# A change to a kernel

A Trainium2 kernel in raw Bass. Each change is traced through the code before it is run; then its result is given, and at the end why.

## The inputs

From the reference program:

~~~python
D_MODEL = 1024
BATCH = 1
SEQ = 256
DEPTH = 2
N_MEM = 256
XA_HEADS = 4
XA_HD = D_MODEL // XA_HEADS
W_A = D_MODEL
H_A = 8
HD_A = W_A // H_A
CONV_A = 4
C_RG = 8.0
W_B = D_MODEL // 2
POOL_WINDOWS = (2, 4, 8, 16)
G_B = len(POOL_WINDOWS)
HD_B = W_B // G_B
IN_AB = 2 * W_A + W_B
OUT_AB = W_A + W_B
CONV_C = 31
D_FF = 3 * D_MODEL
CONV_F = 3
EPS = 1e-6
N_EVEN = (DEPTH + 1) // 2
N_ODD = DEPTH // 2
DEPTH_2 = 1
HEAD_DIM = 64
BLOCK = 128
DIL_PATTERNS = ((128, 1), (512, 4), (2048, 16))
N_DIL_GROUPS = 3
DIL_HEADS_PER_GROUP = 8
DIL_HEADS = N_DIL_GROUPS * DIL_HEADS_PER_GROUP
DIL_WIDTH = DIL_HEADS * HEAD_DIM
DIL_MERGED = DIL_HEADS_PER_GROUP * HEAD_DIM
SWA_WINDOW = 128
SWA_Q_HEADS = 16
SWA_KV_HEADS = 2
SWA_Q_WIDTH = SWA_Q_HEADS * HEAD_DIM
SWA_KV_WIDTH = SWA_KV_HEADS * HEAD_DIM
IN_WIDTHS = (DIL_WIDTH, DIL_WIDTH, DIL_WIDTH, SWA_Q_WIDTH, SWA_KV_WIDTH, SWA_KV_WIDTH, D_MODEL, D_MODEL)
IN_WIDTH = sum(IN_WIDTHS)
MOE_GROUPS = 4
EXPERTS_PER_GROUP = 8
def setup_inputs(seed=0):
    out = dict(first_inputs(seed))
    for name, value in second_inputs(seed + 1).items():
        if name != "x":
            out[name + "_2"] = value
    return out
def setup_inputs(seed=0):
    import zlib
    import numpy as np
    out = dict(_drawn_inputs(seed))
    spreads = {}
    factors = {'a_gate_x_b': 8.0,
     'a_gate_a_b': 8.0,
     'c_norm': 8.501,
     'c_b_pw1': 14.597,
     'c_ln_b': 7.907,
     'c_b_pw2': 2.7,
     'xa_norm': 8.0,
     'xa_mem_norm': 6.512,
     'f_dw_b': 8.106,
     'b_group_2': 8.0,
     'b_router_2': 2.939,
     'c_dw_b': 8.0,
     'c_ln_g': 3.129}
    for name, (base, spread) in spreads.items():
        noise = np.random.default_rng([zlib.crc32(name.encode()), seed]).standard_normal(out[name].shape)
        drawn = base * np.exp(spread * noise) if base else spread * noise
        out[name] = __import__('jax').numpy.asarray(drawn.astype(out[name].dtype))
    for name, factor in factors.items():
        out[name] = (out[name] * factor).astype(out[name].dtype)
    return out
~~~

## The kernel

This version passes the check below. Parts that the changes do not touch are left out, as marked.

~~~python
from contextlib import ExitStack, contextmanager
import numpy as np
import concourse.bass as bass
from concourse import mybir
F32 = mybir.dt.float32
F32R = mybir.dt.float32r
ACT = mybir.ActivationFunctionType
ALU = mybir.AluOpType
AX = mybir.AxisListType
P = 128
T = 256
TT = T // P
# ... lines 13 to 34 left out
AHEAD = 3
# ... lines 36 to 110 left out
MAP = [("raw", 48), ("wh", 16), ("wl", 16), ("x", 8), ("ah", 8), ("al", 8), ("mh", 8), ("ml", 8),
       ("yh", 12), ("yl", 12), ("arena", 46), ("konst", 6.5), ("cols", 3.25), ("tmp", 7), ("memr", 1)]
# ... lines 113 to 116 left out
def glu_slab(base, J, kind, j):
    if kind == "d":
        return base + (6 + 3 * j if j <= J - 3 else 3 * J - (J - j))
# ... lines 120 to 150 left out
def ffn0(name):
    return FJ * int(name[-1])
# ... lines 153 to 164 left out
        self.eng, self.chain, self.count, self.last, self.before = eng, chain, {}, None, []
    def done(self, ins, sem=None):
        sem = self.chain if sem is None else sem
        if self.last is not None:
            self.before = self.before[-1:] + [(self.last, self.count[self.last.name])]
        ins.then_inc(sem, 1)
        base, k = self.count.get(sem.name, (None, 0))
        self.count[sem.name] = (base, k + 1)
        self.last = sem
    def fence(self, back=0):
        if self.last is not None:
            sem, (base, k) = self.before[-back] if back else (self.last, self.count[self.last.name])
            self.eng.wait_ge(sem, k if base is None else base + k)
# ... lines 178 to 180 left out
        before = {s.name: self.count.get(s.name, (None, 0))[1] for s in raised}
# ... lines 182 to 191 left out
def program(nc, stream, cols_in, konst_in, masks_in, x_in, mem_in, router_in, out):
    ctx = ExitStack()
    with ctx:
# ... lines 195 to 198 left out
        def S(name):
            if name not in sems:
                sems[name] = ctx.enter_context(nc.semaphore(name))
            return sems[name]
# ... lines 203 to 211 left out
        yh = sb("yh", "yh", 0, [P, 12, T], F32R)
        yl = sb("yl", "yl", 0, [P, 12, T], F32R)
# ... lines 214 to 229 left out
        shifted0 = sb("shifted0", "yh", 0, [P, EARLY_C, TURNS, T + CONV_C - TURNS + 1])
# ... lines 231 to 235 left out
        hid = sb("hid", "arena", 31, [P, 2, T])
# ... lines 237 to 259 left out
        ring_y = sb("ring_y", "yh", 0, [P, 6, SLAB])
# ... lines 261 to 373 left out
        def glu_steps(J):
            trips = (J - 6) // 4
# ... lines 376 to 467 left out
        def _(act):
            A = Program(act, S("scalar_chain"))
            def split(s):
                if s.base >= S0["moe"] or unsplit(s.base):
                    return
                wait_raw(act, s)
                if S0["v1"] <= s.base < S0["v1"] + SPLIT:
                    wait_slab(act, s + -(SPLIT + CW))
                elif S0["q0"] <= s.base < S0["q0"] + SPLIT:
                    wait_slab(act, s + -(SPLIT + 12))
                elif s.base >= S0["gk"] + SPLIT:
                    wait_slab(act, s + -SPLIT)
                A.done(act.activation(wh[:, s.base % SPLIT, :], raw[:, slot_of(s.base), :], ACT.Copy), w_hi)
# ... lines 481 to 520 left out
                    wait_emptied(act, USE0["abin"] + 4 + h)
                    A.done(act.activation(xr[:, h, :], z[:, 8 + h, :], ACT.Identity, bias=col("a_conv_b", h),
                                          scale=col("a_conv_w", h * CONV_A + CONV_A - 1)), S("xr_first"))
                if 8 <= n < 12:
                    mem_hi(0, 2 * n - 16)
                    mem_hi(0, 2 * n - 15)
                if n >= 14:
                    gelu(n - 14)
            act.wait_ge(S("decay"), 1)
            act.wait_ge(S("pooled"), 4)
            for n in range(4):
                split(At(gate_slab(n) + AHEAD))
                if n == 0:
                    gelu(6)
                    gelu(7)
                for h in (2 * n, 2 * n + 1):
                    u = USE0["gk"] + 5 * n + h % 2
                    act.wait_ge(S("gate_products"), h + 1)
                    if h >= 2:
                        act.wait_ge(S("root_in"), h - 1)
                    A.fence()
                    A.done(act.activation(t[h % 2][:], pw[u % 4][:, 0:T], ACT.Tanh, bias=hbx[:, h:h + 1], scale=0.5))
                    A.done(act.activation(t[2 + h % 2][:], pw[u % 4][:, T:2 * T], ACT.Tanh, bias=hba[:, h:h + 1],
                                          scale=0.5), empty_a)
                    A.fence()
                    A.done(act.activation(a_t[:, h, :], t[2 + h % 2][:], ACT.Exp, bias=n4sp[:, h:h + 1],
                                          scale=n4sp[:, h:h + 1]))
                    A.done(act.activation(z[:, 8 + h, :], t[2 + h % 2][:], ACT.Tanh, bias=p4sp[:, h:h + 1],
                                          scale=p4sp[:, h:h + 1]), S("gates_through"))
                    split(At(k0_slab(h) + AHEAD))
            split(At(S0["v0"] + AHEAD))
            act.wait_ge(S("root_in"), 8)
            A.done(act.activation(z[:, 8:16, :], z[:, 8:16, :], ACT.Sqrt, scale=0.25), S("root"))
            for n in range(8):
                if n < 7:
                    split(At(S0["v0"] + n + 1 + AHEAD))
            for n in range(8):
                split(At(S0["about"] + n + AHEAD))
            act.dma_start(masks[:], masks_in).then_inc(S("masks_in"), 16)
            def row_splits(phase):
                for n in range(dict(PHASES)[phase]):
                    split(At(S0[phase] + n + AHEAD))
            def x_exp(l, h):
                for qt in range(TT):
                    r = 2 * h + qt
                    act.wait_ge(S("cross_max"), 2 * XH * l + r + 1)
                    A.done(act.activation(prob[:, h % 2, qt, :], acc[1 + r % 3][:, 0:T], ACT.Exp,
                                          bias=nmax[:, qt:qt + 1], accum_out=den[:, qt:qt + 1]), S("cross_scalar"))
            def x_turned(l, h):
                for qt in range(TT):
                    act.wait_ge(mm_done, x_count(X_PE, l, "turn", h, qt))
                    b = pw[(USE0[f"x{l}"] + x_bank("turn", h) + qt) % 4][:, 0:T]
                    A.done(act.activation(pt[:, h % 2, :, qt * P:qt * P + P], b.rearrange("p (a q) -> p a q", a=TT),
                                          ACT.Copy), empty_a)
            def x_high(l, h):
                act.wait_ge(mm_done, x_count(X_PE, l, "mix", h))
                b = pw[(USE0[f"x{l}"] + x_bank("mix", h)) % 4][:, :]
                A.done(act.activation(yh[:, 2 * h:2 * h + 2, :], b.rearrange("p (a q) -> p a q", a=2), ACT.Copy),
                       S("cross_scalar"))
            def cross(l):
                for n in range(KC):
                    split(At(S0[f"q{l}"] + n + AHEAD))
                    for c in range(2 * n - 8, 2 * n - 6) if l == 0 and n >= 4 else ():
                        mem_hi(1, c)
                    if n == 6:
                        x_exp(l, 0)
                x_exp(l, 1)
                x_turned(l, 0)
                x_exp(l, 2)
                x_high(l, 0)
                x_turned(l, 1)
                x_exp(l, 3)
                x_high(l, 1)
                x_turned(l, 2)
                x_turned(l, 3)
                x_high(l, 2)
                x_high(l, 3)
            def glu(name, J):
                base = S0[name]
                def step(j, i=None):
# ... lines 601 to 614 stand in the diff
                raised = {w_hi: 12, S("ffn_hid_hi"): 4, S("ffn_act"): 4}
                with A.loop(trips, raised, S("ffn_hid_hi")) as i:
                    for j in range(4, 8):
                        step(j, i)
                for j in range(rest, J):
                    step(j)
                for n in range(2):
                    split(At(base + 3 * J - 2 + n + AHEAD))
            for n in range(8, 12):
                split(At(S0["about"] + n + AHEAD))
            squares(x, lambda c: wait_new_x(act, "about", c), "xa_norm0")
            act.dma_start(mem1[:], mem_in).then_inc(S("mem_again"), 16)
            cross(0)
            row_splits("wo0")
            squares(x, lambda c: wait_new_x(act, "wo0", c), "f_norm0")
            glu("f0", FJ)
            squares(x, lambda c: wait_new_x(act, "f0", c), "c_norm")
            def glu_tanh(c):
                wait_emptied(act, USE0["pw1"] + 2 * c + 1)
                tb = t[2 * (c % 2) + 1][:]
                A.done(act.activation(tb, tb, ACT.Tanh, bias=hbc[:, c:c + 1], scale=0.5), S("glu_tanh"))
            for n in range(24):
                split(At(S0["pw1"] + n + AHEAD))
                if n % 2 == 0 and 2 <= n <= 16:
                    glu_tanh(n // 2 - 1)
            for n in range(4):
                split(At(S0["v1"] + n))
            for c in range(KC):
                wait_slab(act, At(S0["cw"] + c))
                A.done(act.activation(cv[:, c, :], conv_acc(c)[:, 0:T], ACT.Identity, bias=col("c_dw_b", c)),
                       S("conv_out"))
            split(At(S0["v1"] + 4))
            for c in range(KC):
                act.wait_ge(S("ln_centred"), c + 1)
                A.done(act.activation(sq[:, c, :], cv[:, c, :], ACT.Square), sq_ready)
            split(At(S0["v1"] + 5))
            split(At(S0["v1"] + 6))
            for c in range(KC):
                act.wait_ge(S("ln_scaled"), c + 1)
                A.done(act.activation(cv[:, c, :], cv[:, c, :], ACT.Silu, bias=col("c_ln_b", c),
                                      scale=col("c_ln_g", c)))
                A.fence()
                A.done(act.activation(yh[:, c, :], cv[:, c, :], ACT.Copy), S("ln_hi"))
                if c % 2 == 1:
                    split(At(S0["v1"] + 7 + c // 2))
            row_splits("pw2")
            squares(x, lambda c: wait_new_x(act, "pw2", c), "xa_norm1")
            cross(1)
            row_splits("wo1")
            squares(x, lambda c: wait_new_x(act, "wo1", c), "f_norm1")
            glu("f1", FJ)
            act.wait_ge(S("gain_squares"), 1)
            squares(x, lambda c: wait_new_x(act, "f1", c), "both")
            for n in range(46):
                split(At(S0["win"] + n + AHEAD))
            def turned_out2(m, g):
                act.wait_ge(S("a2_turned"), before(m) + g + 1)
                if before(m) + g >= 2:
                    act.wait_ge(S("a2_mixed"), before(m) + g - 1)
                for e in range(2):
                    A.done(act.activation(pt2[:, tile_no(m, g, e), :], turn_bank(m, e)[:, 0:3 * P], ACT.Copy), S("a2_pt"))
            def exps(m, qt):
                act.wait_ge(S("a2_max"), 2 * m + qt + 1)
                for e in range(2):
                    s_ap, n = sc[:, m % 2, e, 0:groups(m), keys_of(qt)], 2 * qt + e
                    A.done(act.activation(s_ap, s_ap, ACT.Exp, bias=nmax4[:, n:n + 1], accum_out=den4[:, n:n + 1]),
                           S("a2_exp"))
            def ahead2(m, k):
                for phase, n in FILLS[m][k:k + 1]:
                    split(At(S0[phase] + n + AHEAD))
            gates_taken = 0
            for m in range(NH + 1):
                ahead2(m, 0)
                if m < NH:
                    if m >= 4:
                        if m > 4:
                            turned_out2(m - 1, 0)
                        exps(m, 0)
                        exps(m, 1)
                        act.wait_ge(S("a2_sink"), m - 3)
# ... lines 695 to 720 left out
                if m >= 1:
                    act.wait_ge(S("a2_mixed"), before(m))
                    A.done(act.activation(yh[:, m - 1, :], pw[2][:, 0:T], ACT.Copy), S("attn2_hi"))
            act.dma_start(rk[:], router_in).then_inc(S("router_in"), 16)
            for c in range(KC):
                act.wait_ge(S("mixed"), c + 1)
                A.done(act.activation(yh[:, c, :], gt[:, c, :], ACT.Copy, scale=0.5), S("mixed_hi"))
# ... lines 728 to 775 left out
                A.done(act.activation(silu[:], pw[0][:, :], ACT.Silu), S("silu"))
            for j in range(4):
                gather_out(At(j))
            moe_schedule(A, {S("expert_out_hi"): 8, S("hidden_turned_out"): 4, S("gathered_out"): 8,
                             S("slots_turned_out"): 4, S("silu"): 4}, S("silu"), period)
            last = PAIRS_E - 1
            y_hi(last - 1, None, 0)
            y_hi(last - 1, None, 1)
            turned_out(At(last))
            y_hi(last, None, 0)
            y_hi(last, None, 1)
            act.wait_ge(S("overflow_known"), 1)
            over = act.value_load(overflow[0:1, 0:1], min_val=0, max_val=1)
            with act.If(over > 0):
                with act.Fori(0, NE) as i:
                    act.wait_ge(S("dense_products"), i + 1)
                    for q in range(TT):
                        act.activation(dense_silu[:, q, :], pw[2 * q][:, :], ACT.Silu, scale=rcol[:, q:q + 1]) \
                            .then_inc(S("dense_silu"), 1)
                    act.wait_ge(S("dense_turns"), i + 1)
                    for n in range(2):
                        act.activation(dense_turned[:, 2 * n:2 * n + 2, :],
                                       pw[n][:, :].rearrange("p (c t) -> p c t", c=2), ACT.Copy) \
                            .then_inc(S("dense_turned"), 1)
            squares(x, lambda c: wait_new_x(act, "moe", c))
        @block.gpsimd
        def _(pool):
            G = Program(pool, S("pool_chain"))
            def split(s):
                if s.base >= S0["moe"] or unsplit(s.base) or split_no(s.base) % 2 == 0:
                    return
                pool.wait_ge(w_hi, s.of(lambda n: split_no(n) + 1))
                G.done(pool.tensor_tensor(wl[:, s.base % SPLIT, :], raw[:, slot_of(s.base), :],
                                          wh[:, s.base % SPLIT, :].bitcast(F32), ALU.subtract), w_lo_p)
            def splits(s, n):
                for k in range(n):
                    split(At(s + k + AHEAD))
            def rstd(name, dst=rcol, src=ms):
                pool.wait_ge(ms_ready, NORMS[name] + 1)
                G.fence()
                G.done(pool.tensor_tensor(dst, src, mhalf, ALU.pow), rstd_ready)
            pool.wait_ge(S("constants"), 1)
            rstd("ab")
            pool.wait_ge(S("mem_in"), 32)
            for n in range(20):
                if n + AHEAD >= 20:
                    split(At(S0["abin"] + n + AHEAD))
                if n == 4:
                    rstd("mem")
                if n in (7, 10, 13, 16):
                    g = (n - 7) // 3
                    wait_emptied(pool, USE0["abin"] + g)
                    src = z[:, 16 + g, :]
                    for j in range(g + 1):
                        d, dst = 1 << j, t[2 + j % 2][:]
                        G.fence()
                        G.done(pool.tensor_copy(dst[:, 0:d], src[:, 0:d]))
                        G.done(pool.tensor_tensor(dst[:, d:T], src[:, d:T], src[:, 0:T - d], ALU.add))
                        src = dst
                    G.fence()
                    G.done(pool.tensor_tensor(src, src, inv[:, g, :], ALU.mult))
                    G.fence()
                    G.done(pool.tensor_tensor(z[:, 16 + g, :], src, z[:, 16 + g, :], ALU.subtract), S("pooled"))
            splits(S0["gk"], 12)
            splits(S0["v0"], 8)
            splits(S0["about"], 12)
            for n in range(KC):
                split(At(S0["q0"] + n + AHEAD))
                if n == 1:
                    rstd("xa0")
                if n == 3:
                    pool.wait_ge(S("mem_again"), 16)
                    pool.wait_ge(rstd_b_ready, NORMS["mem"] + 1)
                for c in range(2 * n - 6, 2 * n - 4) if 3 <= n < 7 else ():
                    G.done(pool.tensor_tensor(mem1[:, c, :], mem1[:, c, :], mem_rstd[:], ALU.mult),
                           S("mem_normed"))
            splits(S0["wo0"], 8)
            def glu(name, J):
                base = S0[name]
                def step(j, i=None):
# ... lines 856 to 870 stand in the diff
                with G.loop(trips, {w_lo_p: 6, S("ffn_hid_lo"): 4}, S("ffn_hid_lo")) as i:
                    for j in range(4, 8):
                        step(j, i)
                for j in range(rest, J):
                    step(j)
                splits(base + 3 * J - 2, 2)
            glu("f0", FJ)
            for n in range(24):
                split(At(S0["pw1"] + n + AHEAD))
                if n == 1:
                    rstd("c")
            for n in range(6):
                split(At(S0["v1"] + n))
            rstd("ln")
            for n in range(6, 8 + AHEAD):
                split(At(S0["v1"] + n))
            splits(S0["pw2"], 8)
            splits(S0["q1"], 2)
            rstd("xa1")
            splits(S0["q1"] + 2, 14)
            glu("f1", FJ)
            splits(S0["win"], 2)
            rstd("mix")
            rstd("final", r_final, ms_final)
            splits(S0["win"] + 2, 60 + 20)
            rstd("moe")
            rstd("out")
        @block.vector
        def _(dve):
            V = Program(dve, S("vector_chain"))
            def split(s):
                if s.base >= S0["moe"] or unsplit(s.base) or split_no(s.base) % 2 == 1:
                    return
                dve.wait_ge(w_hi, s.of(lambda n: split_no(n) + 1))
                V.done(dve.tensor_tensor(wl[:, s.base % SPLIT, :], raw[:, slot_of(s.base), :],
                                         wh[:, s.base % SPLIT, :].bitcast(F32), ALU.subtract), w_lo_v)
            def splits(s, n):
                for k in range(n):
                    split(At(s + k + AHEAD))
            def norm_parts(name, bank=0):
                dve.wait_ge(stat_full, NORMS[name] + 1)
                V.fence()
                V.done(dve.tensor_scalar(parts_of(name), acc[bank][:, 0:T], 1.0 / (32 * D),
                                         0.0 if name == "mix" else EPS / P, ALU.mult, ALU.add),
                       parts_ready)
            def norm_mean(name, bank=0):
                dve.wait_ge(col_full, NORMS[name] + 1)
                V.done(dve.tensor_copy(ms, acc[bank][:, 0:TT]), ms_ready)
            def norm_diag(name, r=rcol):
                dve.wait_ge(rstd_ready, NORMS[name] + 1)
                V.fence()
                for q in range(TT):
                    V.done(dve.tensor_scalar(diag[:, q, :], ident[:], r[:, q:q + 1], None, ALU.mult), diag_ready)
            def norm_spread(name, dst, bank=0):
                norm_diag(name)
                norm_take(name, dst, bank)
            def norm_take(name, dst, bank=0):
                dve.wait_ge(bc_full, spread_no(name))
                V.fence()
                V.done(dve.tensor_copy(dst, acc[bank][:, T:2 * T]), rstd_b_ready)
                V.fence()
            def pair_lo_parts(pair, gain):
                for c in range(KC):
                    dve.wait_ge(pair_hi, KC * PAIRS[pair] + c + 1)
                    V.done(dve.scalar_tensor_tensor(al[:, c, :], x[:, c, :], gain_of(gain, c),
                                                    ah[:, c, :].bitcast(F32), ALU.mult, ALU.subtract), pair_lo)
            def take_sums(phase, bias=None):
                for c in range(KC):
                    if phase != "moe":
                        wait_acc(dve, phase, c)
                    if c == 0:
                        V.fence()
                    if bias is None:
                        ins = dve.tensor_tensor(x[:, c, :], acc_of(c), x[:, c, :], ALU.add)
                    else:
                        ins = dve.scalar_tensor_tensor(x[:, c, :], acc_of(c), col(bias, c), x[:, c, :],
                                                       ALU.add, ALU.add)
                    V.done(ins, acc_out)
            def col_out(name, n, dst, scale=None, by=None, slab=None):
                u = USE0[name] + n
                wait_slab(dve, At(S0[name] + (n if slab is None else slab)))
# ... lines 952 to 999 left out
            def mem_lo(l, c):
                dve.wait_ge(S("m_hi"), KC * l + c + 1)
                src = mem1 if l else mem
                V.done(dve.scalar_tensor_tensor(ml[:, c, :], src[:, c, :], col(f"mem_norm{l}", c),
                                                mh[:, c, :].bitcast(F32), ALU.mult, ALU.subtract), S("m_lo"))
# ... lines 1005 to 1066 left out
                root_input(2 * n + 1)
                split(At(k0_slab(2 * n + 1) + AHEAD))
                slab_out(k0_slab(2 * n + 1), u + 4, k_t[:, 2 * n + 1, :])
            split(At(S0["v0"] + AHEAD))
            for n in range(8):
                if n < 7:
                    split(At(S0["v0"] + n + 1 + AHEAD))
                dve.wait_ge(S("root"), 1)
                V.fence()
                V.done(dve.tensor_tensor(xr[:, n, :], xr[:, n, :], z[:, 8 + n, :], ALU.mult))
                V.fence()
                V.done(dve.tensor_tensor_scan(z[:, 8 + n, :], a_t[:, n, :], xr[:, n, :], 0.0, ALU.mult, ALU.add))
                V.fence()
                dve.wait_ge(S("gate_gelu"), n + 1)
                V.done(dve.tensor_tensor(xr[:, n, :], z[:, 8 + n, :], z[:, n, :], ALU.mult), S("ya_ready"))
                if n == 4:
                    v0_out(0)
            v0_out(1)
            splits(S0["about"], 12)
            take_sums("about")
            def values_out(name, half):
                wait_slab(dve, At(S0[name] + 4 * half + 3))
                for q in range(TT):
                    u = USE0[name] + 2 * half + q
                    V.done(dve.tensor_copy(v_m[:, q, half * 512:half * 512 + 512], pw[u % 4][:, :]), empty_v)
            def x_max(l, h):
                for qt in range(TT):
                    r = 2 * h + qt
                    dve.wait_ge(mm_done, x_count(X_PE, l, "score", h, qt))
                    V.fence()
                    V.done(dve.tensor_reduce(nmax[:, qt:qt + 1], acc[1 + r % 3][:, 0:T], AX.X, ALU.max, negate=True),
                           S("cross_max"))
            def x_scale(l, h):
                for qt in range(TT):
                    dve.wait_ge(S("cross_scalar"), x_count(X_ACT, l, "exp", h, qt))
                    V.done(dve.reciprocal(rec[:, qt:qt + 1], den[:, qt:qt + 1]))
                    V.fence()
                    V.done(dve.tensor_scalar(prob[:, h % 2, qt, :], prob[:, h % 2, qt, :], rec[:, qt:qt + 1], None,
                                             ALU.mult), S("cross_prob"))
            def x_low(l, h):
                dve.wait_ge(S("cross_scalar"), x_count(X_ACT, l, "high", h))
                b = pw[(USE0[f"x{l}"] + x_bank("mix", h)) % 4][:, :]
                V.done(dve.tensor_tensor(yl[:, 2 * h:2 * h + 2, :], b.rearrange("p (a q) -> p a q", a=2),
                                         yh[:, 2 * h:2 * h + 2, :].bitcast(F32), ALU.subtract), empty_v)
            def queries(l):
                for n in range(8):
                    if n == 2:
                        norm_diag(f"xa{l}")
                    split(At(S0[f"q{l}"] + n + AHEAD))
                    if n == 1:
                        norm_parts(f"xa{l}")
                        norm_mean(f"xa{l}")
                    if n == 2:
                        norm_take(f"xa{l}", rstd_b[:])
                        for k in range(3):
                            col_out(f"q{l}", k, q_t[:, k, :], 1.0 / 16, rstd_b[:])
                    elif n > 2:
                        col_out(f"q{l}", n, q_t[:, n, :], 1.0 / 16, rstd_b[:])
                    if n == 5:
                        x_max(l, 0)
                    if n == 6:
                        x_scale(l, 0)
                x_max(l, 1)
                x_scale(l, 1)
                x_max(l, 2)
                x_scale(l, 2)
                x_low(l, 0)
                x_max(l, 3)
                x_scale(l, 3)
                x_low(l, 1)
                x_low(l, 2)
                x_low(l, 3)
            def glu(name, J):
                base, l = S0[name], name[-1]
                def step(j, i=None):
                    st, st4 = (12, 4) if i is not None else (0, 0)
                    g = At(glu_slab(base, J, "g", j), st, i)
                    jj = At(j, st4, i)
                    u = USE0[name] + 2 * j
                    if j == 1:
# ... lines 1147 to 1155 stand in the diff
                        norm_mean(name)
# ... lines 1157 to 1163 stand in the diff
                    V.fence()
                    V.done(dve.tensor_tensor(gpad[:, j % 2, 2:T + 2], pw[(USE0[name] + 2 * j) % 4][:, 0:T],
                                             rstd_b[:], ALU.mult), empty_v)
                    for k in range(CONV_F):
                        w = col(f"f_dw_w{l}", j * CONV_F + CONV_F - 1 - k, 4 * CONV_F, i)
                        V.fence()
                        if k == 0:
                            V.done(dve.tensor_scalar(cf[:, j % 2, :], gpad[:, j % 2, 2:T + 2], w,
                                                     col(f"f_dw_b{l}", j, 4, i), ALU.mult, ALU.add))
                        else:
                            V.done(dve.scalar_tensor_tensor(cf[:, j % 2, :], gpad[:, j % 2, 2 - k:T + 2 - k], w,
                                                            cf[:, j % 2, :], ALU.mult, ALU.add),
                                   S("ffn_conv") if k == CONV_F - 1 else None)
                def up(j, jj, s, u):
                    wait_slab(dve, s)
                    if j >= 2:
                        dve.wait_ge(S("ffn_hid_lo"), (jj + -1).of(lambda n: n + ffn0(name)))
                    V.fence()
                    V.done(dve.tensor_tensor(uf[:, j % 2, :], pw[u % 4][:, 0:T], rstd_b[:], ALU.mult), empty_v)
                    V.fence()
                    dve.wait_ge(S("ffn_act"), (jj + 1).of(lambda n: n + ffn0(name)))
                    V.done(dve.tensor_tensor(hid[:, j % 2, :], cf[:, j % 2, :], uf[:, j % 2, :], ALU.mult),
                           S("ffn_hidden"))
                V.fence()
                V.done(dve.memset(gpad[:, :, 0:2], 0.0))
                trips, rest = glu_steps(J)
                for j in range(4):
                    step(j)
                raised = {w_lo_v: 6, S("ffn_hidden"): 4, empty_v: 8, S("ffn_conv"): 4, S("vector_chain"): 8}
                last = w_lo_v if glu_slab(base, J, "u", 7) % 2 == 0 else S("ffn_hidden")
                with V.loop(trips, raised, last) as i:
                    for j in range(4, 8):
                        step(j, i)
                for j in range(rest, J):
                    step(j)
                splits(base + 3 * J - 2, 2)
            pair_lo_parts("q0", "xa_norm0")
            queries(0)
            for n in range(KC):
                split(At(S0["wo0"] + n + AHEAD))
                if n < 4:
                    mem_lo(1, 2 * n)
                    mem_lo(1, 2 * n + 1)
            take_sums("wo0")
            pair_lo_parts("f0", "f_norm0")
            glu("f0", FJ)
            take_sums("f0")
            pair_lo_parts("pw1", "c_norm")
            V.fence()
            V.done(dve.memset(hpad[:, :, T + CONV_C - 1:], 0.0))
            V.done(dve.memset(hpad[:, :, 0:CONV_C - 1], 0.0), S("conv_padding"))
            for n in range(24):
                if n == 2:
                    norm_diag("c")
                split(At(S0["pw1"] + n + AHEAD))
                if n == 1:
                    norm_parts("c")
                    norm_mean("c")
                if n == 2:
                    norm_take("c", rstd_b[:])
                if 2 <= n < 18:
                    for k in ([0, 1, 2] if n == 2 else [n] if n < 16 else []):
                        c, ta, tb = k // 2, t[2 * (k // 2 % 2)][:], t[2 * (k // 2 % 2) + 1][:]
                        V.fence()
                        col_out("pw1", k, tb if k % 2 else ta, by=rstd_b[:])
                        if k % 2:
                            dve.wait_ge(S("glu_tanh"), c + 1)
                            V.done(dve.tensor_scalar(tb, tb, 0.5, 0.5, ALU.mult, ALU.add))
                            V.fence()
                            V.done(dve.scalar_tensor_tensor(hpad[:, c, CONV_C - 1:T + CONV_C - 1], ta, col("c_b_pw1", c), tb,
                                                            ALU.add, ALU.mult), S("glu_out"))
                if n >= 16:
                    col_out("k1", n - 16, k_t[:, n - 16, :])
            split(At(S0["v1"]))
            split(At(S0["v1"] + 2))
            dve.wait_ge(S("ln_mean"), 1)
            for c in range(KC):
                V.done(dve.scalar_tensor_tensor(cv[:, c, :], acc[0][:, 0:T], -1.0 / D, cv[:, c, :],
                                                ALU.mult, ALU.add), S("ln_centred"))
            split(At(S0["v1"] + 4))
# ... lines 1244 to 1252 left out
            for c in range(KC):
                dve.wait_ge(S("ln_hi"), c + 1)
                V.done(dve.tensor_tensor(yl[:, c, :], cv[:, c, :], yh[:, c, :].bitcast(F32), ALU.subtract),
# ... lines 1256 to 1274 left out
            for n in range(46):
# ... lines 1276 to 1295 left out
                for k in ([0, 1, 2] if n == 2 else [n] if n > 2 else []):
# ... lines 1297 to 1310 left out
                    elif k == 44:
                        col_out("win", 38, k2[:, 12, :], by=rstd_b[:], slab=44)
# ... lines 1313 to 1354 left out
            def mix_lo(m):
                dve.wait_ge(S("attn2_hi"), m + 1)
                V.done(dve.tensor_tensor(yl[:, m, :], pw[2][:, 0:T], yh[:, m, :].bitcast(F32), ALU.subtract),
# ... lines 1358 to 1414 left out
            for c in range(KC):
                dve.wait_ge(S("mixed_hi"), c + 1)
                V.done(dve.scalar_tensor_tensor(yl[:, c, :], gt[:, c, :], 0.5, yh[:, c, :].bitcast(F32),
                                                ALU.mult, ALU.subtract), S("mixed_lo"))
# ... lines 1419 to 1440 left out
            def h_by_token_lo(j):
                dve.wait_ge(S("h_turned_hi"), j + 1)
                q, w = j // 2, slice(512 * (j % 2), 512 * (j % 2) + 512)
                V.done(dve.scalar_tensor_tensor(htok_lo[:, q, w], pw[j][:, :], rcol[:, q:q + 1],
                                                htok_hi[:, q, w].bitcast(F32), ALU.mult, ALU.subtract),
# ... lines 1446 to 1462 left out
            each(lambda q: dve.tensor_tensor(gap(q), m2(q), m1(q), ALU.subtract), S("expert_gap"))
# ... lines 1464 to 1498 left out
            def y_lo(pp, h):
                dve.wait_ge(S("expert_out_hi"), pp.of(lambda n: 2 * n + h + 1))
                w = slice(512 * h, 512 * h + 512)
                V.done(dve.tensor_tensor(ye_lo[:, w], pw[2 + h][:, :], ye_hi[:, w].bitcast(F32), ALU.subtract),
# ... lines 1503 to 1555 left out
        def _(pe):
# ... lines 1557 to 1643 left out
            def row_slab(s, k, first, last):
                wait_split(pe, s)
                for n in range(KC):
                    ins = tile3(acc_of(n), s, n, yh[:, k, :], yl[:, k, :], first and n % 2 == 0, last,
# ... lines 1648 to 1761 left out
            def glu(name, J):
# ... lines 1763 to 1769 left out
                def row(j, jj, s, last=False):
                    pe.wait_ge(S("ffn_hid_lo"), (jj + 1).of(lambda n: n + ffn0(name)))
                    row_slab(s, j % 4, j == 0, last)
                def step(j, i=None):
                    st, st4 = (12, 4) if i is not None else (0, 0)
                    g, jj = At(glu_slab(base, J, "g", j), st, i), At(j, st4, i)
# ... lines 1776 to 1788 left out
                trips, rest = glu_steps(J)
# ... lines 1790 to 1794 left out
                for j in range(rest, J):
                    step(j)
                for j in (J - 2, J - 1):
                    row(j, At(j), At(glu_slab(base, J, "d", j)), last=(j == J - 1))
# ... lines 1799 to 2183 left out
def _glu_slabs(g, u, d, J):
    out = np.empty((3 * J, P, SLAB), np.float32)
    for j in range(J):
        out[glu_slab(0, J, "g", j)] = g[j]
        out[glu_slab(0, J, "u", j)] = u[j]
        out[glu_slab(0, J, "d", j)] = d[j]
# ... lines 2190 to 2285 left out
~~~

## The check

Each version is built for the chip and then run in the instruction-level simulator with its race detector on. The run must end, and the outputs must be finite and agree with the reference within bounds. A version can fail by a data race, a semaphore race, a deadlock, NaN or inf, wrong values, a read of memory that it has not written, or a refusal by the build. The simulator fills memory that was never written with NaN and refuses most reads of bytes that still belong to an earlier tile.

## Change 1, to the kernel above

~~~diff
--- before.py
+++ after.py
@@ -601,14 +601,19 @@
                     def slab(kind):
                         return At(glu_slab(base, J, kind, j), 12 if i is not None else 0, i)
                     jj = At(j, 4 if i is not None else 0, i)
-                    split(slab("g") + AHEAD)
+                    if j != 1:
+                        split(slab("g") + AHEAD)
                     split(slab("u") + AHEAD)
+                    if j == 0:
+                        split(slab("u") + (1 + AHEAD))
                     act.wait_ge(S("ffn_conv"), (jj + 1).of(lambda n: n + ffn0(name)))
                     A.done(act.activation(cf[:, j % 2, :], cf[:, j % 2, :], ACT.Gelu_apprx_tanh), S("ffn_act"))
-                    if j >= 2:
+                    if 2 <= j < J - 1:
                         split(At(slab("u").base + 1 + AHEAD, 12 if i is not None else 0, i))
                     act.wait_ge(S("ffn_hidden"), (jj + 1).of(lambda n: n + ffn0(name)))
                     A.done(act.activation(yh[:, j % 4, :], hid[:, j % 2, :], ACT.Copy), S("ffn_hid_hi"))
+                    if j == J - 1:
+                        split(slab("u") + (1 + AHEAD))
                 trips, rest = glu_steps(J)
                 for j in range(4):
                     step(j)
@@ -856,15 +861,18 @@
                     st = 12 if i is not None else 0
                     g = At(glu_slab(base, J, "g", j), st, i)
                     jj = At(j, 4 if i is not None else 0, i)
-                    split(g + AHEAD)
+                    if j != 1:
+                        split(g + AHEAD)
                     split(g + (1 + AHEAD))
-                    if j >= 2:
-                        split(g + (2 + AHEAD))
                     if j == 0:
                         rstd(name)
+                    if j != 1 and j < J - 1:
+                        split(g + (2 + AHEAD))
                     pool.wait_ge(S("ffn_hid_hi"), (jj + 1).of(lambda n: n + ffn0(name)))
                     G.done(pool.tensor_tensor(yl[:, j % 4, :], hid[:, j % 2, :], yh[:, j % 4, :].bitcast(F32),
                                               ALU.subtract), S("ffn_hid_lo"))
+                    if j == J - 1:
+                        split(g + (2 + AHEAD))
                 trips, rest = glu_steps(J)
                 for j in range(4):
                     step(j)
@@ -1147,9 +1155,12 @@
                         norm_take(name, rstd_b[:])
                         gate(0, At(0), At(base), None)
                         up(0, At(0), At(base + 1), USE0[name] + 1)
-                    split(g + AHEAD)
+                    if j != 1 and j < J - 1:
+                        split(g + AHEAD)
                     if j >= 1:
                         gate(j, jj, g, i)
+                    if j == J - 1:
+                        split(g + AHEAD)
                     split(g + (1 + AHEAD))
                     if j == 0:
                         norm_parts(name)
@@ -1157,7 +1168,9 @@
                         norm_diag(name)
                     if j >= 1:
                         up(j, jj, g + 1, u + 1)
-                    if j >= 2:
+                    if j == J - 1:
+                        dve.wait_ge(S("ffn_hid_lo"), j + 1 + ffn0(name))
+                    if j != 1:
                         split(g + (2 + AHEAD))
                 def gate(j, jj, g, i):
                     wait_slab(dve, g)
~~~

### Trace

1. Hunks in diff order.
   - ACT `glu.step`: the split at `g + AHEAD` is skipped for j = 1. A split at `u + 4` is added for j = 0, and for j = J-1 the `u + 4` split moves behind the `yh` copy. Touches `wh`, `raw`, `w_hi`.
   - Pool `glu.step`: the same regrouping. j = 0 gains `g + 5`, placed after `rstd`; j = 1 loses `g + 3`; j = J-1 moves `g + 5` behind the `yl` write. Touches `wl`, `w_lo_p`.
   - DVE `glu.step`: j = 1 loses `g + 3`, and j = J-1 does it after `gate`.
   - DVE tail: a new wait on `ffn_hid_lo` at j = J-1; `g + 5` now runs for j = 0 as well as j >= 2. Touches `wl`, `w_lo_v`.

2. Slab numbers and sizes. The "d" rule prints 6 + 3j, and 3J-(J-j) for the last two. The g/u lines are left out. A gapless order with `u = g + 1` (DVE uses `g + 1` for up) gives g0..u1 = 0..3, g2, u2, d0 = 4, 5, 6, then g = 3j-2, u = 3j-1 for j >= 2. D_FF/P gives J = 24, so g23 = 67, u23 = 68, d21 = 69, d22 = 70, d23 = 71. `ring_y` with six slabs over the 12 + 12 KiB of yh and yl gives 4 KiB a slab, so `wh` at 16 KiB holds SPLIT = 4 slots. A split of slab s therefore waits for the PE to finish slab s-4.

3. Is any slab split twice, missed or out of order on ACT?
   - Old: j=0: 3, 4; j=1: 5, 6; j=2: 7, 8, 9; j=23: 70, 71, 72; tail 73, 74.
   - New: j=0: `g+3` = 3, `u+3` = 4, `u+(1+AHEAD)` = 5; j=1: `u+3` = 6 only; j=2: 7, 8, 9; j=23: 70, 71, then 72 after the copy; tail `base + 3J - 2 + n + AHEAD` = 73, 74.
   - The sequence is identical, so `w_hi` counts keep their meaning.

4. The same for Pool and DVE. Pool: j=0: 3, 4, 5; j=1: 6; j=2: 7, 8, 9; j=23: 70, 71, then 72. DVE: j=0: 3, 4 and, through `if j != 1`, 5; j=1: 6; j=2: 7, 8, 9; j=23: 70, 71, 72, since `j < J - 1` fails for the first place and `if j == J - 1` supplies it after `gate`. Each engine acts on its parity of `split_no`, so `w_lo_p` and `w_lo_v` also rise in the old order.

5. Do the loops still match their declared raises? `A.loop` unrolls j = 4..7, repeated trips = (24-6)//4 = 4 times, covering 4..19; rest is 20..23. In the body j is the Python integer 4..7, so neither the j = 0, 1 nor the j = 23 branch fires. Twelve `w_hi`, six `w_lo_p`, six `w_lo_v` remain. The last `done` of the body is `ffn_hid_hi` on ACT, `ffn_hid_lo` on Pool, and on DVE still the slab `u + 4` split or `ffn_hidden`. Step 3 before the loop is also unchanged, so loop entry fences see the same last semaphore. This closes.

6. Can the earlier split of slab 5 at j = 0 deadlock? ACT now waits for slab 1 before `act.wait_ge(S("ffn_conv"), ...)`. PE slab 1 needs splits of slab 1, made AHEAD in the previous phase, and a bank freed by earlier DVE or ACT work already issued. Pool runs `rstd(name)` before its slab 5 split, and DVE runs `norm_parts`, `norm_mean`, `norm_diag` before its own, so the norm chain needs nothing that slab 5 holds up. DVE's `norm_take` comes at j = 1 and needs the PE broadcast, which is fed by `diag`. Pool's wait for `w_hi` of slab 5 depends on ACT, whose split waits for the slab's load and for PE slab 1. `queries` has the compatible order: `norm_diag`, split of slab 5, `norm_take`. The PE's own order around the norm is left out, but slab 1 needs no later output of these three engines. No cycle shows.

7. Can the last step deadlock? DVE at j = 23: `gate` waits slab 67, whose splits were made at j = 22 (67, 68, 69). It raises `ffn_conv`. ACT before its conv wait splits 70 (needs slab 66) and 71 (needs slab 67), both already PE-reachable. DVE then splits 70, 71, and `up` waits slab 68 and `ffn_act`; ACT issues that gelu after the conv. `ffn_hidden` rises, ACT copies to `yh` and raises `ffn_hid_hi`, and Pool, which has only splits 70 and 71 ahead, raises `ffn_hid_lo` to 24 + ffn0. The new DVE wait asks exactly `j + 1 + ffn0(name)` = 24 + ffn0. Nothing on that chain awaits DVE's split 72, so the wait ends.

8. Does moving split 72 behind the copy expose `yh[:, 23 % 4, :]`? That slot 3 was read by PE row 19, slab d19 = 63. Before the copy ACT has still waited, through split 71, for slab 67, and the Trainium skill states that matmuls start and complete in program order. So row 19 is done. Pool's `yl` slot is covered because it waits `ffn_hid_hi`, raised after that. For j = 22 and earlier the `u + 4` split still precedes the copy; at j = 0 and 1, no row of this phase has used those slots.

9. Are `wh` and `wl` safe under the moved splits? Each ACT split still calls its own wait on s-4, and each lo split waits `w_hi` for its slab; the PE's consumption of s-4 implied the lo half of s-4 was read from `wh` beforehand. Slab 72 reuses slab 68's slot: ACT waits for 68 explicitly. No wait was removed without its split.

10. DVE same-engine hazards. The skill warns that the DRAIN does not make a read-after-write safe without a semaphore. At j = 1 `gate(1)` now follows `up(0)` directly; `gate` runs `V.fence()` before writing `gpad[:, 1]`, and each tap fences again. At j = 23, `up` fences before writing `uf`, and again before `hid`. The moved splits share no operand with them. `hid[:, 1]` at j = 23 is guarded by `ffn_hid_lo` >= 22, meaning hidden 21 has been read.

11. Are operands legal? `slab("u") + (1 + AHEAD)` uses the same At-plus-integer form as `g + (1 + AHEAD)`; the new wait takes a plain integer, as `act.wait_ge(S("decay"), 1)` does. No new tensor, space or PSUM access arises.

12. Weighing: the riskiest points are the slab 72 split after the `yh` copy, closed by the slab 67 wait of split 71, and the new DVE wait, closed by Pool raising `ffn_hid_lo` before its split 72. The edit reorders issue and adds one DVE wait, with identical split sequences. The forecast is that the version passes, with small doubt from the left-out PE order.

Verdict before the run: it passes the check (chance of passing: 92 in 100).

### Result

The version passed the check. It also gave the right result on a Trainium2 chip.

## Why change 1 passed

A near version failed with a semaphore race:

~~~text
SemaphoreRace: DVE (I-5286) increments semaphore 223:ffn_hid_lo from 23 to 24 and is not ordered after PE (I-9468)'s wait for it >= 23, which can be met by Pool (I-4026) (incremented it to 23) and also by this update: on hardware the wait may pass after either.
~~~

From that version to this one:

~~~diff
--- before.py
+++ after.py
@@ -867,11 +867,11 @@
                     if j == 0:
                         rstd(name)
-                    if j != 1:
+                    if j != 1 and j < J - 1:
                         split(g + (2 + AHEAD))
-                    if j == J - 1:
-                        return
                     pool.wait_ge(S("ffn_hid_hi"), (jj + 1).of(lambda n: n + ffn0(name)))
                     G.done(pool.tensor_tensor(yl[:, j % 4, :], hid[:, j % 2, :], yh[:, j % 4, :].bitcast(F32),
                                               ALU.subtract), S("ffn_hid_lo"))
+                    if j == J - 1:
+                        split(g + (2 + AHEAD))
                 trips, rest = glu_steps(J)
                 for j in range(4):
@@ -1170,8 +1170,5 @@
                         up(j, jj, g + 1, u + 1)
                     if j == J - 1:
-                        dve.wait_ge(S("ffn_hid_hi"), j + 1 + ffn0(name))
-                        V.fence()
-                        V.done(dve.tensor_tensor(yl[:, j % 4, :], hid[:, j % 2, :], yh[:, j % 4, :].bitcast(F32),
-                                                 ALU.subtract), S("ffn_hid_lo"))
+                        dve.wait_ge(S("ffn_hid_lo"), j + 1 + ffn0(name))
                     if j != 1:
                         split(g + (2 + AHEAD))
~~~

The likeliest break is the last step's low half. `ffn_hid_lo` carries only a count, and the PE's row 22 waits for 23, row 23 for 24. In this version Pool makes every printed increment, `yl` write by `yl` write on its one queue, so count 23 can only mean that `yl` for j = 22 is written. The DVE only waits: `dve.wait_ge(S("ffn_hid_lo"), j + 1 + ffn0(name))`.

In the near version Pool returned at j = J-1 and the DVE wrote that `yl` and raised `ffn_hid_lo` itself. Before that it had waited for `ffn_hid_lo` >= 22 in `up` and for `ffn_hid_hi` >= 24, but not for Pool's 23rd increment. The DVE could therefore supply 23 while Pool's write of `yl[:, 2, :]` was outstanding. The message names this: DVE (I-5286) is not ordered after PE (I-9468)'s wait for >= 23, which Pool (I-4026) also meets.

The rule behind the message: where two engines raise one semaphore, an increment by one that can also meet a wait meant for the other's increment must be ordered after that wait or after the increments that the wait counted. The skill adds that engines synchronise only through semaphores. The near version on a chip: not run.

The trace in hindsight. Step 7 comes nearest to deciding: "Pool, which has only splits 70 and 71 ahead, raises `ffn_hid_lo` to 24 + ffn0". It proves that the new DVE wait ends, but no step asks which engines can raise the semaphore that the PE awaits, so the near version's fault was not tested.

The recount holds: g23 = 67, u23 = 68, d19 = 63, d21 = 69, tail splits 73 and 74. Steps 2 and 5 infer the g/u numbering, SPLIT = 4, and rest = 20 from left-out lines; step 6 leaves the PE's order around the norm open. The pass settles in the simulator that no cycle arises; the separate chip run gave the right result.

To carry over. When a change moves one iteration's write and its increment to another engine, check whether that increment can meet an earlier count wait before the former engine's last increment has arrived.
